# A change to a kernel

A Trainium2 kernel in raw Bass. Each change is traced through the code before it is run; then its result is given, and at the end why.

## The inputs

From the reference program:

~~~python
D_MODEL = 1024
BATCH = 1
SEQ = 512
DEPTH = 2
DEC_BATCH = 8
DEC_SEQ = 16
PAST_LEN = 256
CHUNK = 64
WINDOW = 128
WINDOW_CHUNKS = WINDOW // CHUNK
H_A = 8
KV_A = 2
G_A = H_A // KV_A
HD_A = 64
H_B = 8
Q_LORA = 384
KV_LORA = 256
NOPE_B = 64
ROPE_B = 32
HALF_B = ROPE_B // 2
V_B = 64
ROPE_THETA = 10000.0
N_BUCKETS = 32
MAX_DISTANCE = 128
D_FF = int(math.ceil(8 * D_MODEL / 3 / 256)) * 256
EPS = 1e-6
QBLOCK = 128
NEG = -1e30
SPLITS = [H_A * HD_A, KV_A * HD_A, KV_A * HD_A, Q_LORA, KV_LORA, ROPE_B, D_MODEL, D_MODEL]
D_IN = sum(SPLITS)
SPLIT_IDX = [int(i) for i in np.cumsum(SPLITS)[:-1]]
kernel_name = 'hybrid_swa_sink_mla_streaming_step'
_drawn_inputs = setup_inputs
def setup_inputs(seed: int = 0) -> dict:
    key = jax.random.key(seed)
    ks = jax.random.split(key, 24)
    def nrm(i, shape, scale):
        return jax.random.normal(ks[i], shape, jnp.float32) * scale
    wrows = min(WINDOW, PAST_LEN)
    return {
        'x_prompt': nrm(0, (BATCH, SEQ, D_MODEL), 1.0),
        'x_sample': nrm(1, (DEC_BATCH, DEC_SEQ, D_MODEL), 1.0),
        'cache_a_k': nrm(2, (DEPTH, DEC_BATCH, wrows, KV_A, HD_A), 1.0),
        'cache_a_v': nrm(3, (DEPTH, DEC_BATCH, wrows, KV_A, HD_A), 1.0),
        'cache_b_ckv': nrm(4, (DEPTH, DEC_BATCH, PAST_LEN, KV_LORA), 1.0),
        'cache_b_kpe': nrm(5, (DEPTH, DEC_BATCH, PAST_LEN, ROPE_B), 1.0),
        'rel_table': nrm(6, (N_BUCKETS, H_A), 0.5),
        'g_mix': 1.0 + nrm(7, (DEPTH, D_MODEL), 0.01),
        'w_in': nrm(8, (DEPTH, D_MODEL, D_IN), D_MODEL ** -0.5),
        'sink_a': nrm(9, (DEPTH, H_A), 0.5),
        'g_cq': 1.0 + nrm(10, (DEPTH, Q_LORA), 0.01),
        'w_uq': nrm(11, (DEPTH, Q_LORA, H_B * (NOPE_B + ROPE_B)), Q_LORA ** -0.5),
        'g_ckv': 1.0 + nrm(12, (DEPTH, KV_LORA), 0.01),
        'w_ukv': nrm(13, (DEPTH, KV_LORA, H_B * (NOPE_B + V_B)), KV_LORA ** -0.5),
        'w_oa': nrm(14, (DEPTH, H_A * HD_A, D_MODEL), (H_A * HD_A) ** -0.5),
        'w_ob': nrm(15, (DEPTH, H_B * V_B, D_MODEL), (H_B * V_B) ** -0.5),
        'w_out': nrm(16, (DEPTH, D_MODEL, D_MODEL), D_MODEL ** -0.5),
        'g_ffn': 1.0 + nrm(17, (DEPTH, D_MODEL), 0.01),
        'w_gate': nrm(18, (DEPTH, D_MODEL, D_FF), D_MODEL ** -0.5),
        'w_up': nrm(19, (DEPTH, D_MODEL, D_FF), D_MODEL ** -0.5),
        'w_down': nrm(20, (DEPTH, D_FF, D_MODEL), D_FF ** -0.5),
        'g_final': 1.0 + nrm(21, (D_MODEL,), 0.01),
    }
def setup_inputs(seed=0):
    import zlib
    import numpy as np
    out = dict(_drawn_inputs(seed))
    spreads = {}
    factors = {'g_mix': 5.52,
     'sink_a': 64.0,
     'g_cq': 8.0,
     'g_ckv': 5.74,
     'g_ffn': 5.419,
     'g_final': 30.078}
    for name, (base, spread) in spreads.items():
        noise = np.random.default_rng([zlib.crc32(name.encode()), seed]).standard_normal(out[name].shape)
        drawn = base * np.exp(spread * noise) if base else spread * noise
        out[name] = __import__('jax').numpy.asarray(drawn.astype(out[name].dtype))
    for name, factor in factors.items():
        out[name] = (out[name] * factor).astype(out[name].dtype)
    return out
~~~

## The kernel

This version passes the check below. Parts that the changes do not touch are left out, as marked.

~~~python
import math
from contextlib import ExitStack
import numpy as np
import concourse.bass as bass
from concourse import mybir
F32 = mybir.dt.float32
F32R = mybir.dt.float32r
ALU = mybir.AluOpType
ACT = mybir.ActivationFunctionType
AX = mybir.AxisListType
P = 128
D_MODEL, DEPTH = 1024, 2
SEQ, DEC_BATCH, DEC_SEQ, PAST = 512, 8, 16, 256
CHUNK, WINDOW = 64, 128
KV_A, G_A, HD_A = 2, 4, 64
H_B, NOPE, ROPE, V_B = 8, 64, 32, 64
Q_LORA, KV_LORA = 384, 256
D_FF = 2816
# ... lines 19 to 21 left out
T = SEQ + DEC_BATCH * DEC_SEQ
HALF = T // 2
KD = D_MODEL // P
KQ, KC = Q_LORA // P, KV_LORA // P
# ... lines 26 to 28 left out
SCALE_A, SCALE_B = HD_A**-0.5, QK_B**-0.5
SEEN = PAST - (PAST // CHUNK - 1) * CHUNK
KEYS_A = SEEN + DEC_SEQ
KEYS_B = PAST + DEC_SEQ
REL = 192
FF_PASSES = [8, 8, D_FF // P - 16]
N_IN = 12
GATES = 2 * KD
GATES_A = 1 + N_CHUNK // 2 + DEC_BATCH // 4
# ... lines 38 to 40 left out
UNIT_GB = UNIT_UKV + 2
UNIT_MERGE = UNIT_GB + GATES - GATES_A + 1
UNIT_OUT = UNIT_MERGE + KD
UNIT_FF = UNIT_OUT + KD
UNITS = UNIT_FF + sum(2 * n + KD for n in FF_PASSES)
# ... lines 46 to 49 left out
TILE_UV = TILE_UK + H_B // 2
TILE_MERGE = TILE_UV + N_QT
TILE_OUT = TILE_MERGE + 2 * KD
# ... lines 53 to 59 stand in the diff
O_SA, O_B = N_CHUNK, N_CHUNK + DEC_BATCH
O_SB = O_B + N_QT
O_GROUPS = O_SB + DEC_BATCH
# ... lines 63 to 75 left out
def gate_started(j):
    part = gate_part(j)
    return part[0] if part and part[1] == 0 else None
def gate_ended(j):
    part = gate_part(j)
# ... lines 81 to 87 left out
class Signal:
    def __init__(self, sem, per_layer, first=0):
        self.sem, self.per_layer, self.first, self.n, self.base = sem, per_layer, first, 0, None
    def layer(self, l):
        self.base, self.n = l * self.per_layer + self.first, 0
    def fire(self, ins):
# ... lines 94 to 99 stand in the diff
    def leave(self, times):
        assert self.n == self.at + self.each, (self.n - self.at, self.each)
        self.base, self.n = self.kept, self.at + self.each * times
    def done(self):
        assert self.n == self.per_layer, (self.n, self.per_layer)
def build(nc, io):
    with ExitStack() as ctx:
        base = (nc.sbuf_base + 31) // 32 * 32
        arena = [base]
        def at(name, shape, dt, offset):
            return nc.alloc_sbuf_tensor_at(name, shape, dt, offset=offset)
        def keep(name, shape, dt=F32):
            size = 4 * int(np.prod(shape[1:]))
            t = at(name, shape, dt, arena[0])
            arena[0] += (size + 31) // 32 * 32
            return t
        def sem(name):
            return ctx.enter_context(nc.semaphore(name))
        xT = keep("xT", [P, KD, T])
        h_hi, h_lo = keep("h_hi", [P, KD, T], F32R), keep("h_lo", [P, KD, T], F32R)
        w_raw = keep("w_raw", [P, 2, KD * P])
        w_hi, w_lo = keep("w_hi", [P, 2, KD * P], F32R), keep("w_lo", [P, 2, KD * P], F32R)
        ident, ones = keep("ident", [P, P]), keep("ones", [P, P])
        rope_cos, rope_sin, rope_sign = keep("rope_cos", [P, T]), keep("rope_sin", [P, T]), keep("rope_sign", [P, 1])
        rstd = keep("rstd", [P, T])
        rstd_off = arena[0]
        rstd_q, rstd_c = keep("rstd_q", [P, T]), keep("rstd_c", [P, T])
        sum_off = arena[0]
        sum_x, sum_c = keep("sum_x", [P, T]), keep("sum_c", [P, T])
        sq_off = arena[0]
        sq = keep("sq", [P, 2, T])
        bias_p, bias_s = keep("bias_p", [P, 4, WINDOW]), keep("bias_s", [P, KEYS_A])
        g_norm = keep("g_norm", [P, 2 * DEPTH + 1, KD])
        g_cq, g_ckv = keep("g_cq", [P, DEPTH, KQ]), keep("g_ckv", [P, DEPTH, KC])
        sink_p, sink_s = keep("sink_p", [P, DEPTH, 4]), keep("sink_s", [P, DEPTH, 1])
# ... lines 135 to 140 stand in the diff
        B0 = A0 + 8 * T * 4
        qB = at("qB", [P, H_B, T], F32, B0)
# ... lines 143 to 148 stand in the diff
        cvn = at("cvn", [DEC_SEQ, DEC_BATCH, KV_LORA], F32, B0)
        C0 = B0 + H_B * T * 4
        kB = at("kB", [QK_B, H_B, SEQ], F32, C0)
        cq_hi = at("cq_hi", [P, KQ, T], F32R, C0)
        cq_lo = at("cq_lo", [P, KQ, T], F32R, C0 + KQ * T * 4)
        cq_raw = at("cq_raw", [P, KQ, T], F32, A0 + 4 * T * 4)
# ... lines 155 to 179 left out
        end = I0 + 4 * KC * KEYS_B * 4
        assert end <= nc.sbuf_usable_end, (end, nc.sbuf_usable_end)
        mix_hi, mix_lo = at("mix_hi", [P, KD, T], F32R, A0), at("mix_lo", [P, KD, T], F32R, A0 + KD * T * 4)
# ... lines 183 to 188 stand in the diff
        rel_row = at("rel_row", [8, REL], F32, A0 + 64 + 4 * REL)
        acc = ctx.enter_context(nc.psum_tensor("acc", [P, 2, 2, 512], F32))
        psS = ctx.enter_context(nc.psum_tensor("psS", [P, 2, 512], F32))
        psU = ctx.enter_context(nc.psum_tensor("psU", [P, 2, 512], F32))
        psT, psO = psU[:, 0, :], psU[:, 1, :]
        bank = [psS[:, 0, :], psS[:, 1, :], psT, psO]
        const_loaded = sem("const_loaded")
        x_loaded = [sem(f"x_loaded{k}") for k in range(KD)]
        g_loaded = sem("g_norm_loaded")
        table_loaded = sem("table_loaded")
        consts_made = sem("consts_made")
        rel_done, rel_copied, rel_stored = sem("rel_done"), sem("rel_copied"), sem("rel_stored")
        bias_loaded = sem("bias_loaded")
        w_loaded = [sem("w_loaded0"), sem("w_loaded1")]
        s_w_hi, s_w_lo, w_started = sem("w_hi_made"), sem("w_lo_made"), sem("unit_started")
        acc_full, s_evac = sem("acc_full"), sem("evacuated")
        s_h, s_xsum, s_csum = sem("h_ready"), sem("xsum_ready"), sem("csum_ready")
        s_sq, s_warm = sem("squared"), sem("table_loaded_early")
        stat_done, s_sqrt = sem("stat_done"), sem("sqrt_done")
# ... lines 208 to 222 left out
        s_ohi, s_osplit = sem("o_hi_ready"), sem("o_split_ready")
        s_sig, s_mix, s_silu, s_act = sem("gate_tanh_done"), sem("mix_ready"), sem("silu_done"), sem("act_ready")
        gate_full, s_gate_evac = sem("gate_full"), sem("gate_evacuated")
# ... lines 226 to 231 stand in the diff
        def window_bank(s, g):
            return psS[:, g, :] if s == 0 else acc[:, 1, g, :]
        def score_bank(j):
            return psS[:, j % 2, :] if j % 4 < 2 else acc[:, 1, j % 2, :]
        def acc2(m):
            return acc[:, m % 2, :, 0:HALF]
        def two(ap):
            return ap.rearrange("p (a b) -> p a b", a=2)
        def free3(ap):
            return ap.rearrange("p (a b) -> p a b", b=P)
        def wait_alone(engine, sem_, value):
            engine.wait_ge(sem_, value)
            engine.sem_inc(waits_counted, 1)
        block = ctx.enter_context(nc.Block())
# ... lines 246 to 258 stand in the diff
                sp.dma_start(w_raw[:, slot, :], io["w"][n]).then_inc(w_loaded[slot], 16)
            def loads(l, first, count):
                with sp.Fori(0, count // 2) as i:
                    for s in range(2):
                        load(l * UNITS + i * 2 + (first + s), s)
            for n in range(2, AHEAD_RAW):
                load(n, n % 2)
            for name, t in (("g_cq", g_cq), ("g_ckv", g_ckv), ("sink_p", sink_p), ("sink_s", sink_s)):
                sp.dma_start(t[:, :, :], io[name]).then_inc(const_loaded, 16)
            sp.dma_start(ident[:, :], io["ident"]).then_inc(const_loaded, 16)
            for name, t in (("rope_cos", rope_cos), ("rope_sin", rope_sin), ("rope_sign", rope_sign)):
                sp.dma_start(t[:, :], io[name]).then_inc(const_loaded, 16)
            sp.wait_ge(rel_copied, 1)
            sp.dma_start(io["rel_rows"].rearrange("h (q r) -> h q r", r=REL),
                         rel_row[:, :].unsqueeze(1).to_broadcast([8, CHUNK, REL])).then_inc(rel_stored, 16)
            sp.wait_ge(rel_stored, 16)
            for h in range(8):
                bands = io["rel_rows"][h, CHUNK - 1:CHUNK - 1 + CHUNK * (REL - 1)].rearrange("(q r) -> q r", r=REL - 1)
                hh = h % 2
                sp.dma_start(bias_p[hh * CHUNK:(hh + 1) * CHUNK, h // 2, :], bands[:, 0:WINDOW]).then_inc(bias_loaded, 16)
# ... lines 279 to 285 stand in the diff
                sp.dma_start(va_c[0:SEEN, :, :], io["va_c"][l]).then_inc(acache_loaded, 16)
                loads(l, AHEAD_RAW + 4, N_IN - 6)
                def store_gate(g):
                    sp.wait_ge(s_sig, l * GATES + (g + 1))
                    sp.dma_start(io["gates"][l * GATES + g], gate[:, g % 2, :]).then_inc(gates_stored[g % 2], 16)
                for n in range(N_IN + 2, UNIT_UQ + 3):
# ... lines 292 to 294 left out
                    if n == N_IN + 6:
                        wait_alone(sp, s_kpe, l + 1)
                        sp.wait_ge(s_evac, l * TILES + (CREDIT + N_IN))
# ... lines 298 to 341 left out
                def gates_back(c):
# ... lines 343 to 346 left out
                    for q in range(2):
                        sp.wait_ge(gates_stored[q], l * (8 * GATES) + 16 * (c + 1))
                        sp.dma_start(tmp[2 * (c % 2) + q][:, :], io["gates"][l * GATES + (2 * c + q)]).then_inc(gates_in[c % 2], 16)
# ... lines 350 to 352 left out
                store_gate(GATES - 1)
                for c in range(2, KD):
# ... lines 355 to 385 stand in the diff
            sqr, sqt = Signal(s_sq, 5 + 2 * KD, KD), Signal(s_sqrt, 4)
            def high(l, k, i=None, each=0):
                slot, pair = k % 2, k // 2
                loaded = l * (16 * UNITS // 2) + 16 * (pair + 1)
                used = l * UNITS + k
                if i is not None:
                    loaded, used = loaded + i * (8 * each), used + i * each
                act.wait_ge(w_loaded[slot], loaded)
# ... lines 394 to 411 stand in the diff
            def exps(l, j, parts, width, src, with_sink):
                act.wait_ge(s_maxed, l * JOBS + (j + 1))
# ... lines 414 to 469 left out
            def jobs(l, first, last, exp, turn, out, lead):
                exp(l, first)
                for j in range(first, last):
# ... lines 473 to 483 left out
                    if gate_started(j) is not None:
                        high(l, gate_unit(gate_started(j)) + 1)
# ... lines 486 to 515 stand in the diff
                        act.activation(vwin[:, 4 * r:4 * r + 4, :], free3(bank[r]), ACT.Copy).then_inc(s_vprep_c, 1)
                    else:
                        act.activation(va_c[SEEN:KEYS_A, 4 * (r - 2):4 * (r - 1), :], free3(bank[r])[0:DEC_SEQ],
                                       ACT.Copy).then_inc(s_vprep_c, 1)
# ... lines 520 to 522 left out
                for t, (u, block_) in enumerate(UQ_AT):
                    if block_ == 0:
                        high(l, UNIT_UQ + u + 1)
                    if t >= 2:
                        act.wait_ge(acc_full, l * TILES + (TILE_UQ + t + 1))
                        act.activation(two(qB[0:NOPE, 2 * (t - 2) + 1, :]), acc2(t)[NOPE:P], ACT.Copy,
                                       scale=SCALE_B).then_inc(s_nope, 1)
# ... lines 530 to 568 left out
                unit, tile = UNIT_FF, TILE_FF
                for p, n in enumerate(FF_PASSES):
                    if p == 0:
# ... lines 572 to 574 left out
                        act.wait_ge(s_evac, l * TILES + (CREDIT + tile + 1))
                        act.activation(tmp[0][:, :], tmp[0][:, :], ACT.Silu).then_inc(s_silu, 1)
                        unit, tile, n = unit + 2, tile + 2, n - 1
                    with act.Fori(0, n) as i:
                        high(l, unit + 2, i, 2)
                        act.wait_ge(s_evac, l * TILES + i * 2 + (CREDIT + tile + 1))
                        act.activation(tmp[0][:, :], tmp[0][:, :], ACT.Silu).then_inc(s_silu, 1)
                        high(l, unit + 3, i, 2)
                    unit, tile = unit + 2 * n, tile + 2 * n
                    if p < len(FF_PASSES) - 1:
# ... lines 585 to 590 stand in the diff
                                high(l, unit + c + 2)
                            act.wait_ge(s_evac, l * TILES + (CREDIT + tile + c + 1))
                            if c >= 3:
                                act.wait_ge(s_h, l * 2 * KD + (2 * KD + c - 1))
                            sqr.fire(act.activation(sum_x[:, :] if c == 0 else sq[:, c % 2, :], xT[:, c, :], ACT.Square))
# ... lines 596 to 610 stand in the diff
                pe.wait_ge(s_w_lo, n + 1)
            def tile_free(m):
                pe.wait_ge(s_evac, m + 1)
            def reduce_sum(src, dst):
                for half in range(2):
                    last = pe.matmul(dst[:, half, 0:HALF], ones[:, :], src[:, half * HALF:(half + 1) * HALF],
                                     start=True, stop=True)
                last.then_inc(stat_done, 1)
            pe.wait_ge(table_loaded, 32)
            pe.matmul(psU[0:8, 0, 0:REL], table[:, :], onehot[:, :], start=True, stop=True).then_inc(rel_done, 1)
# ... lines 621 to 769 left out
            def pair(l, i, unit, tile_, hi, lo, n_k, last_wait=None):
                for s in range(2):
                    u, m = l * UNITS + (unit + s), l * TILES + (tile_ + s)
                    if i is not None:
                        u, m = u + i * 2, m + i * 2
                    unit_ready(u)
                    tile_free(m)
                    passes(tile_ + s, s, [(k, hi[:, k, :], lo[:, k, :]) for k in range(n_k)], True, last_wait)
            def first_pair(l, unit, tile_, h_seen, sums):
                for s in range(2):
                    unit_ready(l * UNITS + (unit + s))
                    tile_free(l * TILES + (tile_ + s))
                    for k in range(KD):
                        if s == 0 and k == KD - 2:
                            pe.wait_ge(s_xsum, sums)
                            reduce_sum(sum_x, psS)
                        if s == 0:
                            pe.wait_ge(s_h, h_seen + (k + 1))
                        for w, x, s0, s1 in ((w_hi, h_hi, k == 0, False), (w_hi, h_lo, False, False), (w_lo, h_hi, False, k == KD - 1)):
                            for half in range(2):
                                last = pe.matmul(acc[:, s, half, 0:HALF], w[:, s, k * P:(k + 1) * P],
                                                 x[:, k, half * HALF:(half + 1) * HALF], start=s0, stop=s1)
# ... lines 792 to 802 stand in the diff
                            last = pe.matmul(acc[:, m % 2, half, 0:HALF], w, x[:, half * HALF:(half + 1) * HALF],
                                             start=s0, stop=s1)
                            if starts:
# ... lines 806 to 824 stand in the diff
                for r in range(4):
                    for i in range(4):
                        if r < 2:
                            c = 4 * r + i
                            t0 = max(c - 1, 0) * CHUNK
                            last = pe.transpose(bank[r][:, i * P:(i + 1) * P], vT[:, t0:t0 + P], ident[:, :])
                        else:
                            t0 = SEQ + (4 * (r - 2) + i) * DEC_SEQ
                            last = pe.transpose(bank[r][0:DEC_SEQ, i * P:(i + 1) * P], vT[:, t0:t0 + DEC_SEQ], ident[:, :])
                    last.then_inc(s_vprep, 1)
                pe.wait_ge(s_evac, T0 + (CREDIT + N_IN - 1))
# ... lines 836 to 933 left out
                unit, tile_, seen = UNIT_FF, TILE_FF, 0
                for p, n in enumerate(FF_PASSES):
                    n_k, rest = n, n
                    if p == 0:
                        first_pair(l, unit, tile_, l * 2 * KD + KD, l * 2 + 2)
                        unit, tile_, rest = unit + 2, tile_ + 2, n - 1
                    with pe.Fori(0, rest) as i:
# ... lines 941 to 953 stand in the diff
            def signal(name, s, per, first=0):
                sig[name] = Signal(s, per, first)
                return sig[name]
            chain = signal("chain", dve_chain, N_CHAIN)
            evac = signal("evac", s_evac, TILES, CREDIT)
            hr = signal("h", s_h, 2 * KD, KD)
# ... lines 960 to 965 stand in the diff
            qr = signal("q", s_q, 2)
            newc = signal("newcols", s_newcols, DEC_BATCH)
# ... lines 968 to 974 left out
            def then(s, ins, alone=False):
                v = s.fire(ins)
                if alone:
                    wait_alone(dve, s.sem, v)
                else:
                    dve.wait_ge(s.sem, v)
            def fill(l, m):
                dve.wait_ge(acc_full, l * TILES + (m + 1))
# ... lines 983 to 985 left out
            dve.memset(ones[:, :], 1.0).then_inc(consts_made, 1)
            dve.wait_ge(consts_made, 2)
            for n in range(CREDIT):
                dve.memset(nm[:, 0, n:n + 1], 0.0).then_inc(s_evac, 1)
# ... lines 990 to 1009 stand in the diff
            dve.wait_ge(const_loaded, 16 * 8)
            def invert(l, k, t, alone=False):
                dve.wait_ge(s_sqrt, l * 4 + (k + 1))
                then(chain, dve.reciprocal(t[:, :], t[:, :]), alone)
            def add_square(l, k, i, total, s):
                dve.wait_ge(s_sq, l * (5 + 2 * KD) + (KD + k + 1))
                then(s, dve.tensor_tensor(total[:, :], total[:, :], sq[:, i % 2, :], ALU.add))
            def after(v):
                dve.wait_ge(dve_chain, v)
# ... lines 1019 to 1090 left out
            def jobs(l, first, last, step, lead):
                step(l, first, None)
                for j in range(first, last):
                    step(l, j + 1 if j + 1 < last else None, j)
                    if j == first:
                        gate_out(l, lead)
                    elif gate_ended(j - 1) is not None:
# ... lines 1098 to 1108 stand in the diff
                        add_square(l, j, j, sum_c, csum if j == KQ - 1 else chain)
                for j in range(KC):
# ... lines 1111 to 1215 left out
                for p, n in enumerate(FF_PASSES):
                    with dve.Fori(0, n) as i:
# ... lines 1218 to 1222 left out
                        dve.wait_ge(acc_full, l * TILES + i * 2 + (tile_ + 2))
                        then(evac, dve.tensor_tensor(two(tmp[1][:, :]), acc2(1), two(rstd[:, :]), ALU.mult))
                        dve.wait_ge(s_silu, l * (D_FF // P) + i + (silus + 1))
# ... lines 1226 to 1230 left out
                        for name in each:
                            sig[name].leave(n)
                    tile_, silus = tile_ + 2 * n, silus + n
# ... lines 1234 to 1256 stand in the diff
    exact = nb // 2
    n = np.abs(rel)
    nf = np.maximum(n, 1).astype(np.float32)
# ... lines 1260 to 1263 left out
def _rope_tables():
    pos = np.concatenate([np.arange(SEQ), np.tile(PAST + np.arange(DEC_SEQ), DEC_BATCH)]).astype(np.float32)
    half = ROPE // 2
    inv = np.float32(10000.0) ** (-np.arange(half, dtype=np.float32) / half)
    ang = (inv.astype(np.float32)[:, None] * pos[None, :]).astype(np.float32)
    cos, sin = np.tile(np.cos(ang), (H_B, 1)), np.tile(np.sin(ang), (H_B, 1))
    sign = np.ones((P, 1), np.float32)
# ... lines 1271 to 1277 stand in the diff
        n = l * UNITS
        wi = w_in[l].reshape(KD, P, -1)
# ... lines 1280 to 1295 left out
        half = ROPE // 2
        tiles = [wq[..., NOPE:NOPE + half], wq[..., NOPE + half:]] + [wq[:, :, h:h + 2, :NOPE] for h in range(0, H_B, 2)]
        for (u, first), w in zip(UQ_AT, tiles):
# ... lines 1299 to 1301 left out
        units[n] = wkv[..., :NOPE].transpose(1, 2, 0, 3, 4).reshape(P, KD, P)
# ... lines 1303 to 1320 left out
        for count in FF_PASSES:
# ... lines 1322 to 1333 left out
def kernel(x_prompt, x_sample, cache_a_k, cache_a_v, cache_b_ckv, cache_b_kpe, rel_table, g_mix, w_in, sink_a,
# ... lines 1335 to 1374 left out
    io = {k: nc.dram_tensor(f"in_{k}", v.shape, F32, kind="ExternalInput").ap() for k, v in arrays.items()}
    io |= {k: nc.dram_tensor(f"out_{k}", v, F32, kind="ExternalOutput").ap() for k, v in outs.items()}
    io["rel_rows"] = nc.dram_tensor("rel_rows", (8, CHUNK * REL), F32, kind="Internal").ap()
    io["turned"] = nc.dram_tensor("turned", (DEPTH, 2, P, T), F32, kind="Internal").ap()
    io["gates"] = nc.dram_tensor("gates", (DEPTH * GATES, P, T), F32, kind="Internal").ap()
# ... lines 1380 to 1392 left out
        res.append((p_, np.concatenate([o_, s_], axis=2).reshape(DEPTH, DEC_BATCH, WINDOW, KV_A, HD_A)))
# ... lines 1394 to 1396 left out
    return tuple(np.ascontiguousarray(v) for v in (
        y_p, y_s, res[0][0], res[1][0], parts[0][0], parts[1][0], res[0][1], res[1][1], parts[0][1], parts[1][1]))
~~~

## The check

Each version is built for the chip and then run in the instruction-level simulator with its race detector on. The run must end, and the outputs must be finite and agree with the reference within bounds. A version can fail by a data race, a semaphore race, a deadlock, NaN or inf, wrong values, a read of memory that it has not written, or a refusal by the build. The simulator fills memory that was never written with NaN and refuses most reads of bytes that still belong to an earlier tile. The race detector takes semaphore waits and drains, with what follows from them, as order. Queue order serves between TensorE's matmuls and transposes, except in the row-tile case below; on another engine it does not order a compute instruction's write after an earlier compute instruction's read, whatever the distance. It also counts as data races, when nothing orders them, two engines on one PSUM bank and 32-partition quadrant, reads included; two matmuls from different row tiles of one tiling mode into one bank and quadrant; and two Pool instructions in which different Q7 cores both read or both write the same 16 partitions, the cores being counted from each operand's start partition. A wait on an engine's compute instruction covers its earlier compute instructions. Most reads of SBUF or PSUM bytes last written under another tensor's name are refused, padding included.

## Change 1, to the kernel above

~~~diff
--- before.py
+++ after.py
@@ -53,7 +53,10 @@
 TILE_FF = TILE_OUT + KD
 TILES = TILE_FF + sum(2 * n + KD for n in FF_PASSES)
 AHEAD_RAW, AHEAD_HI = 4, 2
-POOL_Y = (2, 5, 7)
+LEAD = 3
+CUT = 2 * P
+POOL_Y = (2, 5)
+DVE_Y = ((0, 2), (3, 5), (6, 7), (7, 8))
 CREDIT = 2
 J_A, J_SA, J_B, J_SB = 0, N_CHUNK, N_CHUNK + DEC_BATCH, N_CHUNK + DEC_BATCH + N_QT * H_B
 JOBS = J_SB + DEC_BATCH
@@ -94,6 +97,8 @@
         ins.then_inc(self.sem, 1)
         self.n += 1
         return (self.base if self.base is not None else 0) + self.n
+    def skip(self, n):
+        self.n += n
     def enter(self, i, each):
         self.kept, self.each, self.at = self.base, each, self.n
         self.base = self.base + i * each
@@ -135,6 +140,7 @@
         eps, warm = keep("eps", [P, 1]), keep("warm", [P, 1])
         nm, sd = keep("nm", [P, 2, 4]), keep("sd", [P, 2, 4])
         den, se, rd = keep("den", [P, 2, 4]), keep("se", [P, 2, 4]), keep("rd", [P, 2, 4])
+        rstd5 = keep("rstd5", [P, T // P])
         A0 = arena[0]
         o_all = at("o_all", [P, 8, T], F32, A0)
         oaT, obT = o_all[:, 0:4, :], o_all[:, 4:8, :]
@@ -143,6 +149,7 @@
         qA = at("qA", [P, 4 * T], F32, B0)
         qA_p = qA[:, 0:4 * SEQ].rearrange("p (c j q) -> p c j q", j=4, q=CHUNK)
         qA_s = qA[:, 4 * SEQ:4 * T].rearrange("p (b j q) -> p b j q", j=4, q=DEC_SEQ)
+        sq_all = at("sq_all", [P, KD, T], F32, B0)
         kT = at("kT", [P, T], F32, B0 + 16 * T)
         vT = at("vT", [P, T], F32, B0 + 20 * T)
         vwin = at("vwin", [P, N_CHUNK, P], F32, B0 + 24 * T)
@@ -183,6 +190,7 @@
         o_hi = at("o_hi", [P, 8, T], F32R, A0 + 2 * KD * T * 4)
         o_lo = at("o_lo", [P, 8, T], F32R, A0 + 3 * KD * T * 4)
         assert A0 + 4 * KD * T * 4 <= H0
+        diag = at("diag", [P, T], F32, A0 + 2 * KD * T * 4)
         act_hi, act_lo = at("act_hi", [P, KD, T], F32R, A0), at("act_lo", [P, KD, T], F32R, A0 + KD * T * 4)
         table = at("table", [N_BUCKETS, 8], F32, A0)
         onehot = at("onehot", [N_BUCKETS, REL], F32, A0 + 64)
@@ -226,6 +234,11 @@
         gates_stored = [sem("gates_stored0"), sem("gates_stored1")]
         gates_in = [sem("gates_back0"), sem("gates_back1")]
         s_y, s_y_pool, s_xg = sem("y_ready"), sem("y_ready_pool"), sem("x_times_g")
+        s_hhi, s_cq_scaled = sem("h_hi_ready"), sem("cq_scaled")
+        s_part, s_last, s_final_add, s_final_sq = sem("part_full"), sem("last_x"), sem("final_added"), sem("final_squared")
+        s_tokens, s_tok_root, s_tok_inv = sem("token_sums"), sem("token_roots"), sem("token_rstd")
+        s_diag, s_spread_rstd = sem("diag_ready"), sem("rstd_spread")
+        s_spread_again, spread_copied = sem("rstd_spread_again"), sem("rstd_copied")
         dve_chain = sem("dve_chain")
         waits_counted = sem("waits_counted")
         cache_out, new_out, y_out = sem("cache_rows_out"), sem("new_rows_out"), sem("y_out")
@@ -246,13 +259,12 @@
         @block.sync
         def _(sp):
             sp.dma_start(w_raw[:, 0, :], io["w"][0]).then_inc(w_loaded[0], 16)
+            sp.dma_start(g_norm[:, :, :], io["g_norm"]).then_inc(g_loaded, 16)
+            sp.dma_start(w_raw[:, 1, :], io["w"][1]).then_inc(w_loaded[1], 16)
+            for k in range(KD // 2, KD):
+                sp.dma_start(xT[:, k, :], io["xT"][:, k, :]).then_inc(x_loaded[k], 16)
             sp.dma_start(table[:, :], io["rel_table"]).then_inc(table_loaded, 16)
             sp.dma_start(onehot[:, :], io["onehot"]).then_inc(table_loaded, 16)
-            sp.dma_start(g_norm[:, :, :], io["g_norm"]).then_inc(g_loaded, 16)
-            for k in range(KD):
-                sp.dma_start(xT[:, k, :], io["xT"][:, k, :]).then_inc(x_loaded[k], 16)
-                if k == 3:
-                    sp.dma_start(w_raw[:, 1, :], io["w"][1]).then_inc(w_loaded[1], 16)
             def load(n, slot):
                 sp.wait_ge(s_w_hi, n - 1)
                 sp.wait_ge(s_w_lo, n - 1)
@@ -279,7 +291,7 @@
                 sp.dma_start(bias_s[h * DEC_SEQ:(h + 1) * DEC_SEQ, :], bands[0:DEC_SEQ, 0:KEYS_A]).then_inc(bias_loaded, 16)
             sp.dma_start(io["old_k"], io["cache_k"][:, DEC_SEQ:, :]).then_inc(cache_out, 16)
             sp.dma_start(io["old_v"], io["cache_v"][:, DEC_SEQ:, :]).then_inc(cache_out, 16)
-            with sp.Fori(0, DEPTH) as l:
+            for l in range(DEPTH):
                 loads(l, AHEAD_RAW, 4)
                 sp.wait_ge(s_evac, l * TILES + (CREDIT + 1))
                 sp.dma_start(ka_c[:, :, :], io["ka_c"][l]).then_inc(acache_loaded, 16)
@@ -355,31 +367,24 @@
                     load(l * UNITS + (UNIT_MERGE + 1 + c), (1 + c) % 2)
                     gates_back(c)
                 load(l * UNITS + (UNIT_MERGE + 1 + KD), 1)
-                loads(l, UNIT_MERGE + 2 + KD, UNITS + AHEAD_RAW - UNIT_MERGE - 2 - KD)
-            for k in range(KD):
-                if k in POOL_Y:
-                    sp.wait_ge(s_y_pool, POOL_Y.index(k) + 1)
-                else:
-                    sp.wait_ge(s_y, k + 1 - sum(j < k for j in POOL_Y))
-                sp.dma_start(io["yT"][:, k, :], xT[:, k, :]).then_inc(y_out, 16)
-            sp.wait_ge(y_out, 16 * KD)
+                loads(l, UNIT_MERGE + 2 + KD, UNITS + (AHEAD_RAW if l < DEPTH - 1 else 0) - UNIT_MERGE - 2 - KD)
+            for n, (a, b) in enumerate(DVE_Y):
+                sp.wait_ge(s_y, n + 1)
+                sp.dma_start(io["yT"][:, a:b, :], xT[:, a:b, :]).then_inc(y_out, 16)
+            sp.wait_ge(y_out, 16 * (len(DVE_Y) + len(POOL_Y)))
             sp.wait_ge(new_out, 4 * 16 * DEPTH)
             sp.wait_ge(cache_out, 32)
         @block.gpsimd
         def _(pool):
             pool.memset(eps[:, :], EPS).then_inc(consts_made, 1)
-            for s in range(2):
-                pool.wait_ge(s_w_hi, s + 1)
-                pool.tensor_tensor(w_lo[:, s, :], w_raw[:, s, :], w_hi[:, s, :], ALU.subtract).then_inc(s_w_lo, 1)
-            with pool.Fori(0, (DEPTH * UNITS + AHEAD_HI) // 2 - 1) as i:
+            with pool.Fori(0, DEPTH * UNITS // 2 - 1) as i:
                 for s in range(2):
                     pool.wait_ge(s_w_hi, i * 2 + (s + 3))
                     pool.wait_ge(w_started, i * 2 + (s + 2))
                     pool.tensor_tensor(w_lo[:, s, :], w_raw[:, s, :], w_hi[:, s, :], ALU.subtract).then_inc(s_w_lo, 1)
-            pool.wait_ge(s_sqrt, DEPTH * 4 + 1)
-            pool.wait_ge(dve_chain, PROLOGUE_CHAIN + DEPTH * N_CHAIN + 1)
+            pool.wait_ge(s_xg, KD)
+            pool.wait_ge(spread_copied, 1)
             for n, k in enumerate(POOL_Y):
-                pool.wait_ge(s_xg, n + 1)
                 pool.tensor_tensor(xT[:, k, :], xT[:, k, :], rstd[:, :], ALU.mult).then_inc(s_y_pool, 1)
         @block.scalar
         def _(act):
@@ -394,18 +399,29 @@
                 act.wait_ge(w_started, used)
                 act.activation(w_hi[:, slot, :], w_raw[:, slot, :], ACT.Copy).then_inc(s_w_hi, 1)
             def root(l, k, src, dst, n):
+                if l * 4 + k > 0:
+                    act.wait_ge(s_warm, l * 4 + k)
                 act.activation(warm[:, :], eps[:, :], ACT.Sqrt).then_inc(s_warm, 1)
                 act.wait_ge(stat_done, l * 4 + (k + 1))
                 sqt.fire(act.activation(two(dst[:, :]), src[:, :, 0:HALF], ACT.Sqrt, bias=eps[:, 0:1], scale=1.0 / n))
+            for k in range(KD // 2):
+                act.dma_start(xT[:, k, :], io["xT"][:, k, :]).then_inc(x_loaded[k], 16)
+            def first_hi(n):
+                act.wait_ge(w_loaded[n], 16)
+                act.activation(w_hi[:, n, :], w_raw[:, n, :], ACT.Copy).then_inc(s_w_hi, 1)
+            def first_square(k):
+                act.activation(sq_all[:, k, :], xT[:, k, :], ACT.Square).then_inc(s_sq, 1)
+            first_hi(0)
+            act.wait_ge(g_loaded, 16)
             for k in range(KD):
-                if k in (0, 4):
-                    n = k // 4
-                    act.wait_ge(w_loaded[n], 16)
-                    act.activation(w_hi[:, n, :], w_raw[:, n, :], ACT.Copy).then_inc(s_w_hi, 1)
+                if k == LEAD:
+                    first_hi(1)
                 act.wait_ge(x_loaded[k], 16)
-                if k >= 3:
-                    act.wait_ge(s_h, k - 1)
-                act.activation(sum_x[:, :] if k == 0 else sq[:, k % 2, :], xT[:, k, :], ACT.Square).then_inc(s_sq, 1)
+                act.activation(h_hi[:, k, :], xT[:, k, :], ACT.Copy, scale=g_norm[:, 0, k:k + 1]).then_inc(s_hhi, 1)
+                if k >= 4:
+                    first_square(k - 4)
+            for k in range(KD - 4, KD):
+                first_square(k)
             act.wait_ge(rel_done, 1)
             act.activation(rel_row[:, :], psU[0:8, 0, 0:REL], ACT.Copy).then_inc(rel_copied, 1)
             act.wait_ge(consts_made, 2)
@@ -486,30 +502,38 @@
                 out(l, last - 1)
                 if gate_ended(last - 1) is not None:
                     sigmoid(l, gate_ended(last - 1))
-            with act.Fori(0, DEPTH) as l:
+            for l in range(DEPTH):
                 sqr.layer(l)
                 sqt.layer(l)
                 for m in range(N_IN):
                     if m == 0:
+                        act.wait_ge(acc_full, l * TILES + 1)
+                        high(l, AHEAD_HI)
+                        for j in range(2):
+                            act.wait_ge(acc_full, l * TILES + (j + 1))
+                            act.activation(two(cq_raw[:, j, :]), acc2(j), ACT.Copy).then_inc(s_evac, 1)
                         root(l, 0, psS, rstd, D_MODEL)
                     elif m == 1:
                         high(l, m + AHEAD_HI)
-                        act.wait_ge(s_evac, l * TILES + (CREDIT + 1))
+                        act.wait_ge(s_cq_scaled, l * 2 + 1)
                         sqr.fire(act.activation(sum_c[:, :], cq_raw[:, 0, :], ACT.Square))
                     elif m in (2, 3):
-                        act.wait_ge(s_evac, l * TILES + (CREDIT + m))
+                        if m == 2:
+                            act.wait_ge(s_cq_scaled, l * 2 + 2)
+                        else:
+                            act.wait_ge(s_evac, l * TILES + (CREDIT + m))
                         sqr.fire(act.activation(sq[:, (m - 1) % 2, :], cq_raw[:, m - 1, :], ACT.Square))
                     elif m == 4:
                         act.wait_ge(stat_done, l * 4 + 2)
                     if m in (4, 5):
                         act.wait_ge(s_evac, l * TILES + (CREDIT + m))
                         sqr.fire(act.activation(sum_c[:, :] if m == 4 else sq[:, 1, :], ckvT[:, m - 4, :], ACT.Square))
-                    if m != 1 and m < N_IN - 1:
+                    if m == 6:
+                        root(l, 2, psU, rstd_c, KV_LORA)
+                    if 1 < m < N_IN - 1:
                         high(l, m + AHEAD_HI)
-                    if m == 5:
+                    if m == 4:
                         root(l, 1, psS, rstd_q, Q_LORA)
-                    elif m == 6:
-                        root(l, 2, psU, rstd_c, KV_LORA)
                 for r in range(4):
                     act.wait_ge(s_vprep, l * 4 + (r + 1))
                     if r < 2:
@@ -585,6 +609,24 @@
                         with act.Fori(0, KD // 2) as i:
                             high(l, unit + 2, i, 2)
                             high(l, unit + 3, i, 2)
+                    elif l == DEPTH - 1:
+                        act.wait_ge(s_warm, DEPTH * 4)
+                        act.activation(warm[:, :], eps[:, :], ACT.Sqrt).then_inc(s_warm, 1)
+                        for c in range(KD):
+                            if c < KD - 2:
+                                high(l, unit + c + 2)
+                            for n, (t0, t1) in enumerate([(0, T)] if c < KD - 1 else [(0, CUT), (CUT, T)]):
+                                if c < KD - 1:
+                                    act.wait_ge(s_evac, l * TILES + (CREDIT + tile + c + 1))
+                                else:
+                                    act.wait_ge(s_last, n + 1)
+                                if c >= 3 and n == 0:
+                                    act.wait_ge(s_final_add, c - 2)
+                                act.activation(sum_x[:, t0:t1] if c == 0 else sq[:, c % 2, t0:t1], xT[:, c, t0:t1],
+                                               ACT.Square).then_inc(s_final_sq, 1)
+                            if c < KD - 1:
+                                act.activation(xT[:, c, :], xT[:, c, :], ACT.Copy,
+                                               scale=g_norm[:, 2 * DEPTH, c:c + 1]).then_inc(s_xg, 1)
                     else:
                         for c in range(KD):
                             if c < KD - 1:
@@ -596,15 +638,17 @@
                         high(l, unit + KD + 1)
                     unit, tile = unit + KD, tile + KD
                 assert unit == UNITS and tile == TILES
-                sqr.done()
-                sqt.done()
-            act.activation(warm[:, :], eps[:, :], ACT.Sqrt).then_inc(s_warm, 1)
-            act.wait_ge(stat_done, DEPTH * 4 + 1)
-            act.activation(two(rstd[:, :]), psS[:, :, 0:HALF], ACT.Sqrt, bias=eps[:, 0:1],
-                           scale=1.0 / D_MODEL).then_inc(s_sqrt, 1)
-            act.wait_ge(s_h, DEPTH * 2 * KD + KD)
-            for k in POOL_Y:
-                act.activation(xT[:, k, :], xT[:, k, :], ACT.Copy, scale=g_norm[:, 2 * DEPTH, k:k + 1]).then_inc(s_xg, 1)
+                if l < DEPTH - 1:
+                    sqr.done()
+                    sqt.done()
+            act.wait_ge(s_tokens, 1)
+            act.activation(rstd5[:, :], psU[:, 1, 0:T // P], ACT.Sqrt, bias=eps[:, 0:1], scale=1.0 / D_MODEL).then_inc(s_tok_root, 1)
+            act.activation(xT[:, KD - 1, :], xT[:, KD - 1, :], ACT.Copy, scale=g_norm[:, 2 * DEPTH, KD - 1:KD]).then_inc(s_xg, 1)
+            act.wait_ge(s_spread_again, 1)
+            act.activation(two(rstd[:, :]), acc2(0), ACT.Copy).then_inc(spread_copied, 1)
+            for n, k in enumerate(POOL_Y):
+                act.wait_ge(s_y_pool, n + 1)
+                act.dma_start(io["yT"][:, k, :], xT[:, k, :]).then_inc(y_out, 16)
         @block.tensor
         def _(pe):
             def unit_ready(n):
@@ -792,11 +836,49 @@
                                 if s0 and half == 0:
                                     last.then_inc(w_started, 1)
                     last.then_inc(acc_full, 1)
-            def passes(m, slot, blocks, starts, last_wait=None):
+            def lead_block(l, s, k, h_seen):
+                if k == 0:
+                    unit_ready(l * UNITS + s)
+                    tile_free(l * TILES + s)
+                if s == 0:
+                    pe.wait_ge(s_h, h_seen + (k + 1))
+                for w, x, s0, s1 in ((w_hi, h_hi, k == 0, False), (w_hi, h_lo, False, False), (w_lo, h_hi, False, k == KD - 1)):
+                    for half in range(2):
+                        last = pe.matmul(acc[:, s, half, 0:HALF], w[:, s, k * P:(k + 1) * P],
+                                         x[:, k, half * HALF:(half + 1) * HALF], start=s0, stop=s1)
+                        if s0 and half == 0:
+                            last.then_inc(w_started, 1)
+                if k == KD - 1:
+                    last.then_inc(acc_full, 1)
+            def lead_pair(l, h_seen):
+                for k in range(KD + LEAD):
+                    if k < KD:
+                        lead_block(l, 0, k, h_seen)
+                    if k >= LEAD:
+                        lead_block(l, 1, k - LEAD, h_seen)
+            def sum_of_x(l):
+                pe.wait_ge(s_xsum, l * 2 + 1)
+                reduce_sum(sum_x, psS)
+            def sum_of_cq(l):
+                pe.wait_ge(s_csum, l * 2 + 1)
+                pe.wait_ge(s_sqrt, l * 4 + 1)
+                reduce_sum(sum_c, psS)
+            def sum_of_ckv(l):
+                pe.wait_ge(s_csum, l * 2 + 2)
+                pe.wait_ge(rel_copied, 1)
+                reduce_sum(sum_c, psU)
+            def in_tile(l, m, between=None):
+                unit_ready(l * UNITS + m)
+                tile_free(l * TILES + m)
+                passes(m, m % 2, [(k, h_hi[:, k, :], h_lo[:, k, :]) for k in range(KD)], True, None,
+                       None if between is None else lambda: between(l))
+            def passes(m, slot, blocks, starts, last_wait=None, between=None):
                 for a, (bi, xh, xl) in enumerate(blocks):
                     final = a == len(blocks) - 1
                     if last_wait is not None and final:
                         pe.wait_ge(*last_wait)
+                    if between is not None and a == len(blocks) // 2:
+                        between()
                     whi, wlo = w_hi[:, slot, bi * P:(bi + 1) * P], w_lo[:, slot, bi * P:(bi + 1) * P]
                     for w, x, s0, s1 in ((whi, xh, a == 0, False), (whi, xl, False, False), (wlo, xh, False, final)):
                         for half in range(2):
@@ -806,19 +888,32 @@
                                 last.then_inc(w_started, 1)
                                 starts = False
                 last.then_inc(acc_full, 1)
-            with pe.Fori(0, DEPTH) as l:
+            def last_tiles(l, unit, tile_, n_k):
+                u, m = l * UNITS + unit, l * TILES + tile_
+                unit_ready(u)
+                tile_free(m)
+                passes(tile_, unit % 2, [(k, act_hi[:, k, :], act_lo[:, k, :]) for k in range(n_k)], True)
+                unit_ready(u + 1)
+                tile_free(m + 1)
+                s = (unit + 1) % 2
+                for part, (t0, t1) in enumerate([(0, CUT), (CUT, T)]):
+                    for k in range(n_k):
+                        whi, wlo = w_hi[:, s, k * P:(k + 1) * P], w_lo[:, s, k * P:(k + 1) * P]
+                        for w, x, s0, s1 in ((whi, act_hi, k == 0, False), (whi, act_lo, False, False),
+                                             (wlo, act_hi, False, k == n_k - 1)):
+                            last = pe.matmul(acc[:, (tile_ + 1) % 2, part, 0:t1 - t0], w, x[:, k, t0:t1], start=s0, stop=s1)
+                    last.then_inc(s_part, 1)
+            for l in range(DEPTH):
                 T0 = l * TILES
-                first_pair(l, 0, 0, l * 2 * KD, l * 2 + 1)
-                pair(l, None, 2, 2, h_hi, h_lo, KD)
-                pe.wait_ge(s_csum, l * 2 + 1)
-                pe.wait_ge(s_sqrt, l * 4 + 1)
-                reduce_sum(sum_c, psS)
-                pair(l, None, 4, 4, h_hi, h_lo, KD)
-                pe.wait_ge(s_csum, l * 2 + 2)
-                pe.wait_ge(rel_copied, 1)
-                reduce_sum(sum_c, psU)
-                with pe.Fori(0, 3) as i:
-                    pair(l, i, 6, 6, h_hi, h_lo, KD)
+                lead_pair(l, l * 2 * KD)
+                in_tile(l, 2, sum_of_x)
+                in_tile(l, 3)
+                in_tile(l, 4, sum_of_cq)
+                in_tile(l, 5)
+                in_tile(l, 6, sum_of_ckv)
+                in_tile(l, 7)
+                with pe.Fori(0, 2) as i:
+                    pair(l, i, 8, 8, h_hi, h_lo, KD)
                 pe.wait_ge(s_evac, T0 + (CREDIT + KQ + KC + 3))
                 pe.wait_ge(s_sqrt, l * 4 + 3)
                 pe.wait_ge(const_loaded, 16 * 8)
@@ -941,13 +1036,33 @@
                         pair(l, i, unit, tile_, h_hi, h_lo, KD)
                     unit, tile_, seen = unit + 2 * rest, tile_ + 2 * rest, seen + n
                     wait_alone(pe, s_act, l * (D_FF // P) + (seen - 1))
-                    with pe.Fori(0, KD // 2) as i:
-                        pair(l, i, unit, tile_, act_hi, act_lo, n_k, (s_act, l * (D_FF // P) + seen))
+                    seen_all = (s_act, l * (D_FF // P) + seen)
+                    if l < DEPTH - 1 or p < len(FF_PASSES) - 1:
+                        with pe.Fori(0, KD // 2) as i:
+                            pair(l, i, unit, tile_, act_hi, act_lo, n_k, seen_all)
+                    else:
+                        with pe.Fori(0, KD // 2 - 1) as i:
+                            pair(l, i, unit, tile_, act_hi, act_lo, n_k, seen_all)
+                        last_tiles(l, unit + KD - 2, tile_ + KD - 2, n_k)
                     unit, tile_ = unit + KD, tile_ + KD
                 assert unit == UNITS and tile_ == TILES
-            pe.wait_ge(s_xsum, DEPTH * 2 + 1)
-            reduce_sum(sum_x, psS)
-            pe.matmul(psU[:, 0, 0:P], ones[:, :], ident[:, :], start=True, stop=True).then_inc(w_started, 1)
+            def token_sums(src, first, last_, start, stop):
+                for j in range(first, last_):
+                    out = pe.matmul(psU[:, 1, j:j + 1], src[:, j * P:(j + 1) * P], ones[:, 0:1], start=start and j == first,
+                                    stop=stop, skip_group_check=True)
+                return out
+            pe.wait_ge(s_final_add, KD - 2)
+            token_sums(sum_x, 0, T // P, True, False)
+            pe.wait_ge(s_final_sq, KD)
+            token_sums(sq[:, (KD - 1) % 2, :], 0, CUT // P, False, True)
+            pe.wait_ge(s_final_sq, KD + 1)
+            token_sums(sq[:, (KD - 1) % 2, :], CUT // P, T // P, False, True).then_inc(s_tokens, 1)
+            pe.wait_ge(s_diag, 1)
+            for copy_, s in ((psS, s_spread_rstd), (acc[:, 0], s_spread_again)):
+                for half in range(2):
+                    last = pe.matmul(copy_[:, half, 0:HALF], ones[:, :], diag[:, half * HALF:(half + 1) * HALF],
+                                     start=True, stop=True)
+                last.then_inc(s, 1)
         @block.vector
         def _(dve):
             sig = {}
@@ -960,6 +1075,7 @@
             xsum = signal("xsum", s_xsum, 2, 1)
             csum = signal("csum", s_csum, 2)
             cqr = signal("cq", s_cq, KQ)
+            cqs = signal("cqs", s_cq_scaled, 2)
             ckr = signal("ckv", s_ckv, KC)
             csp = signal("csplit", s_csplit, KC)
             kpr = signal("kpe", s_kpe, 1)
@@ -990,20 +1106,28 @@
                 dve.wait_ge(s_evac, n + 1)
             dve.wait_ge(g_loaded, 16)
             count = 0
+            def first_lo(n):
+                dve.wait_ge(s_w_hi, n + 1)
+                dve.tensor_tensor(w_lo[:, n, :], w_raw[:, n, :], w_hi[:, n, :], ALU.subtract).then_inc(s_w_lo, 1)
+            def first_add(k):
+                dve.wait_ge(s_sq, k + 1)
+                if k > 1:
+                    dve.wait_ge(dve_chain, k - 1)
+                a = dve.tensor_tensor(sum_x[:, :], sq_all[:, 0, :] if k == 1 else sum_x[:, :], sq_all[:, k, :], ALU.add)
+                a.then_inc(s_xsum if k == KD - 1 else dve_chain, 1)
+            first_lo(0)
             for k in range(KD):
-                dve.wait_ge(x_loaded[k], 16)
-                dve.tensor_scalar(h_hi[:, k, :], xT[:, k, :], g_norm[:, 0, k:k + 1], None, ALU.mult).then_inc(dve_chain, 1)
-                count += 1
-                dve.wait_ge(dve_chain, count)
-                if k > 0:
-                    dve.wait_ge(s_sq, k + 1)
-                    a = dve.tensor_tensor(sum_x[:, :], sum_x[:, :], sq[:, k % 2, :], ALU.add)
-                    a.then_inc(s_xsum if k == KD - 1 else dve_chain, 1)
-                    if k < KD - 1:
-                        count += 1
-                        dve.wait_ge(dve_chain, count)
+                if k == LEAD:
+                    first_lo(1)
+                dve.wait_ge(s_hhi, k + 1)
                 dve.scalar_tensor_tensor(h_lo[:, k, :], xT[:, k, :], g_norm[:, 0, k:k + 1], h_hi[:, k, :],
                                          ALU.mult, ALU.subtract).then_inc(s_h, 1)
+                if k >= 6:
+                    first_add(k - 5)
+                    count += 1
+            for k in range(3, KD):
+                first_add(k)
+                count += k < KD - 1
             dve.wait_ge(s_h, KD)
             assert count == PROLOGUE_CHAIN
             chain.first = count
@@ -1098,11 +1222,31 @@
                         gate_out(l, gate_ended(j - 1))
                 if gate_ended(last - 1) is not None:
                     gate_out(l, gate_ended(last - 1))
-            with dve.Fori(0, DEPTH) as l:
+            def final(l, tile_):
+                for c in range(KD):
+                    if c < KD - 1:
+                        fill(l, tile_ + c)
+                        then(evac, dve.tensor_tensor(two(xT[:, c, :]), acc2(tile_ + c), two(xT[:, c, :]), ALU.add))
+                        if c > 0:
+                            dve.wait_ge(s_final_sq, c + 1)
+                            dve.tensor_tensor(sum_x[:, :], sum_x[:, :], sq[:, c % 2, :], ALU.add).then_inc(s_final_add, 1)
+                            dve.wait_ge(s_final_add, c)
+                    else:
+                        for part, (t0, t1) in enumerate([(0, CUT), (CUT, T)]):
+                            dve.wait_ge(s_part, part + 1)
+                            dve.tensor_tensor(xT[:, c, t0:t1], acc[:, (tile_ + c) % 2, part, 0:t1 - t0], xT[:, c, t0:t1],
+                                              ALU.add).then_inc(s_last, 1)
+            for l in range(DEPTH):
                 for s in sig.values():
                     s.layer(l)
                 invert(l, 0, rstd)
-                for j in range(KQ):
+                evac.skip(2)
+                for j in range(2):
+                    dve.wait_ge(s_evac, l * TILES + (CREDIT + j + 1))
+                    then(cqs, dve.tensor_tensor(cq_raw[:, j, :], cq_raw[:, j, :], rstd[:, :], ALU.mult))
+                    if j > 0:
+                        add_square(l, j, j, sum_c, chain)
+                for j in range(2, KQ):
                     fill(l, j)
                     then(evac, dve.tensor_tensor(two(cq_raw[:, j, :]), acc2(j), two(rstd[:, :]), ALU.mult))
                     if j > 0:
@@ -1234,23 +1378,28 @@
                     if p < len(FF_PASSES) - 1:
                         for c in range(KD):
                             residual(c, tile_ + c, None, None)
+                    elif l == DEPTH - 1:
+                        final(l, tile_)
                     else:
                         for c in range(KD):
                             residual(c, tile_ + c, 5 + KD + c, g_norm[:, l * 2 + 2, c:c + 1])
                     tile_ += KD
                 assert tile_ == TILES
                 for name, s in sig.items():
-                    assert s.n == s.per_layer, (name, s.n, s.per_layer)
-            dve.wait_ge(s_sqrt, DEPTH * 4 + 1)
-            end_ = chain.first + DEPTH * N_CHAIN
-            dve.reciprocal(rstd[:, :], rstd[:, :]).then_inc(dve_chain, 1)
-            dve.wait_ge(dve_chain, end_ + 1)
-            for k in range(KD):
-                if k not in POOL_Y:
-                    dve.scalar_tensor_tensor(xT[:, k, :], xT[:, k, :], g_norm[:, 2 * DEPTH, k:k + 1], rstd[:, :],
-                                             ALU.mult, ALU.mult).then_inc(s_y, 1)
+                    assert l == DEPTH - 1 or s.n == s.per_layer, (name, s.n, s.per_layer)
+            dve.wait_ge(s_tok_root, 1)
+            dve.reciprocal(rstd5[:, :], rstd5[:, :]).then_inc(s_tok_inv, 1)
+            dve.wait_ge(s_tok_inv, 1)
+            dve.tensor_tensor(free3(diag[:, :]), ident[:, :].unsqueeze(1).to_broadcast([P, T // P, P]),
+                              rstd5[:, :].unsqueeze(2).to_broadcast([P, T // P, P]), ALU.mult).then_inc(s_diag, 1)
+            dve.wait_ge(s_spread_rstd, 1)
+            dve.wait_ge(s_xg, KD)
+            for a, b in DVE_Y:
+                for k in range(a, b):
+                    last = dve.tensor_tensor(two(xT[:, k, :]), two(xT[:, k, :]), psS[:, :, 0:HALF], ALU.mult)
+                last.then_inc(s_y, 1)
 N_CHAIN = 281
-PROLOGUE_CHAIN = 2 * KD - 2
+PROLOGUE_CHAIN = KD - 2
 def _rel_onehot():
     rel = np.arange(REL) - (WINDOW - 1)
     nb = N_BUCKETS // 2
@@ -1271,7 +1420,7 @@
     sign[6 * half:7 * half] = -1
     return cos, sin * sign, (sign * SCALE_B).astype(np.float32)
 def _weight_units(w_in, w_uq, w_ukv, w_oa, w_ob, w_out, w_gate, w_up, w_down):
-    units = np.zeros((DEPTH * UNITS + AHEAD_RAW, P, KD, P), np.float32)
+    units = np.zeros((DEPTH * UNITS, P, KD, P), np.float32)
     cut = np.cumsum([0, 512, 128, 128, Q_LORA, KV_LORA, ROPE, D_MODEL, D_MODEL])
     swap = np.r_[ROPE // 2:ROPE, 0:ROPE // 2]
     for l in range(DEPTH):
~~~

### Trace

1. Hunks in order.
- Constants: `LEAD = 3`, `CUT = 256`, `POOL_Y = (2, 5)`, `DVE_Y`.
- `Signal.skip`.
- New tensors: `rstd5`, `sq_all` at `B0`, `diag` at `A0 + 2*KD*T*4`. New semaphores for the prologue and the tail.
- SP: load order, `l` unrolled, y stores; no padding units in the last layer.
- Pool: the first two `w_lo` go; y multiply for two k.
- ACT: x DMAs, `h_hi` copies, squares into `sq_all`; evacuates tiles 0 and 1; roots moved; new final pass with in-place scaling of `xT`; tail.
- PE: `lead_pair`, `in_tile` with sums inside tiles, `last_tiles`, `token_sums`, spread matmuls.
- DVE: prologue, `cqs`, `final`, tail. Host: fewer units.

2. New tensor space. `sq_all` takes 8*640*4 = 20480 bytes, exactly the span from `B0` to `C0 = B0 + H_B*T*4`. It is written by ACT under its own name before `first_add` reads it. `diag` takes 2560 bytes at A0+40960, which is `C0`; DVE writes it before PE reads it, and those bytes were last in use for `o_hi` or cq data, long before. The place of `ka_c` is left out, so its overlap is not decided. `rstd5` adds 32 bytes.

3. Prologue counts. ACT fires `s_hhi` 8 times and `s_sq` 8 times (squares 0..3 at k = 4..7, then 4..7). DVE runs `first_add(1)` at k = 6 and `first_add(2)` at k = 7, count 2; then k = 3..7 adds four more, count 6 = `KD - 2`. `first_add(7)` waits for chain 6 and fires `s_xsum`. The asserted count holds, and ACT here waits only for DMAs, so no cycle arises.

4. Can Pool overwrite `w_lo` slot 0 while tile 0 still reads it? In `lead_pair` unit 1 starts at k = 3, so `w_started` reaches 2 with tile 0 half done, and Pool's `w_started` wait no longer protects the slot. Pool also waits `s_w_hi` >= 3, fired by `high(l, AHEAD_HI)`, which now follows `act.wait_ge(acc_full, l * TILES + 1)`. Tile 0 is then complete. Unit 3 needs `w_started` 3, after the whole lead pair. This closes.

5. `s_w_lo` and `s_evac` now have two incrementers each. Pool's first increment follows `acc_full` 1, which follows PE's `unit_ready(1)` (`pe.wait_ge(s_w_lo, n + 1)`, value 2), so both DVE increments come first. For `s_evac`, ACT's two follow `acc_full` of tile 0, and by then PE has passed `tile_free` for tile 1, which needs all earlier evacuations. DVE's next comes after `dve.wait_ge(s_evac, l * TILES + (CREDIT + j + 1))`, with `evac.skip(2)` keeping the count. Both are ordered.

6. Is there a deadlock through the moved sums? Tile 2 needs unit 2 and evacuation 3, both issued by ACT before `root(l, 0, ...)`. `sum_of_x` in its middle gives `stat_done` 1, then the root, the inverse, and `s_cq_scaled`. ACT at m = 3 issues `high(l, 5)`, which needs unit 4 started; that precedes the middle of tile 4, where `sum_of_cq` gives `stat_done` 2. At m = 6 the root waits for the sum in tile 6, whose unit came from m = 4 and whose bank needs tile 4 evacuated. No printed wait closes a cycle.

7. `root` repeats a write of `warm`; the added `act.wait_ge(s_warm, l * 4 + k)` orders consecutive writes, and the last layer uses `DEPTH * 4` = 8. Closed.

8. Final pass, PE. `last_tiles` writes part 0 as 256 columns and part 1 as 384, one bank each. DVE reads part 0 only after `s_part` 1, while PE writes the other bank. No `w_started` is fired for the last unit; its readers need only the unit before it. Legal and matched.

9. Final pass, ACT, c = 0: `act.activation(sum_x[:, t0:t1] ..., xT[:, c, t0:t1], ACT.Square).then_inc(s_final_sq, 1)` reads `xT[:, 0, 0:640]`. The next ACT instruction is `act.activation(xT[:, c, :], xT[:, c, :], ACT.Copy, scale=...).then_inc(s_xg, 1)`, which writes the same 2560 bytes per partition. Does a wait lie between them? None is printed: the `for n` body ends with the Square, and under `if c < KD - 1` comes the Copy directly. The waits before the Square (`s_evac`, `s_final_add`) concern earlier work and cannot cover the Square itself.

10. Could queue order serve? The Trainium skill's page on PSUM calls the ScalarE queue strict FIFO, and its ScalarE page says back-to-back ACTIVATEs overlap by about 93 ns. Issue order is thus not completion. The check states that on an engine other than TensorE queue order does not order a write after an earlier read, whatever the distance. The pair in step 9 is exactly that.

11. Other trips. At c = 3 the Square reads `xT[:, 3, :]` after `s_final_add` 1, then the Copy overwrites it, again without a wait on `s_final_sq`. It recurs for c = 0..6. At c = 7 the Copy comes after `act.wait_ge(s_tokens, 1)`; PE fires that after `pe.wait_ge(s_final_sq, KD + 1)`, so that one is ordered. The removed code had cover too: its in-place Copies followed `act.wait_ge(s_h, DEPTH * 2 * KD + KD)`, a DVE count that depends on the squares.

12. Tail. `s_final_sq` reaches 7 + 2 = 9 = `KD + 1`, and `s_final_add` reaches 6 = `KD - 2`. `token_sums` clears the `psU[:, 1]` bits once, overwrites columns 0..4, then adds. `s_xg` reaches 7 + 1 = 8 before DVE and Pool multiply. The y indices of `DVE_Y` and `POOL_Y` cover 0..7, and `y_out` gets six DMAs as awaited. The spread matmuls write `psS` and `acc[:, 0]` after `s_diag`, which follows all evacuations. These close.

13. Weighing. Counts, banks and shapes check out, and the values would be right if ACT ran in order. One fault remains: the in-place Copy of `xT[:, c, :]` after its Square on the ScalarE queue, unordered for seven chunks and on every schedule. The forecast is a data race reported in the last layer's final pass, first at c = 0.

Verdict before the run: it fails with a data race (chance of passing: 10 in 100).

### Result

The version passed the check. It also gave the right result on a Trainium2 chip.

## Why change 1 passed

A near version failed with a data race:

~~~text
PsumBankConflict: PSUM bank conflict (core 0): DVE READ(psS) and the earlier Activation READ(psS) both use PSUM bank 4, partitions 0-31, and nothing orders them: the earlier instruction is Activation instruction #849 and engine DVE is only synchronized with Activation instructions through #848.
Prior Instruction I-2469 : ACT Activation wait:S[rstd_spread]>=1 out=[dt.float32@rstd_60_set:[[640, 128], [1, 640]]] in=[dt.float32@psS_set:[[1024, 128], [512, 2], [1, 320]], 0, 1, 0] func=ActivationFunctionType.Copy  update:S[rstd_copied]++1
[cut]
~~~

From that version to this one:

~~~diff
--- before.py
+++ after.py
@@ -238,5 +238,6 @@
         s_part, s_last, s_final_add, s_final_sq = sem("part_full"), sem("last_x"), sem("final_added"), sem("final_squared")
         s_tokens, s_tok_root, s_tok_inv = sem("token_sums"), sem("token_roots"), sem("token_rstd")
-        s_diag, s_spread_rstd, spread_copied = sem("diag_ready"), sem("rstd_spread"), sem("rstd_copied")
+        s_diag, s_spread_rstd = sem("diag_ready"), sem("rstd_spread")
+        s_spread_again, spread_copied = sem("rstd_spread_again"), sem("rstd_copied")
         dve_chain = sem("dve_chain")
         waits_counted = sem("waits_counted")
@@ -644,6 +645,6 @@
             act.activation(rstd5[:, :], psU[:, 1, 0:T // P], ACT.Sqrt, bias=eps[:, 0:1], scale=1.0 / D_MODEL).then_inc(s_tok_root, 1)
             act.activation(xT[:, KD - 1, :], xT[:, KD - 1, :], ACT.Copy, scale=g_norm[:, 2 * DEPTH, KD - 1:KD]).then_inc(s_xg, 1)
-            act.wait_ge(s_spread_rstd, 1)
-            act.activation(two(rstd[:, :]), psS[:, :, 0:HALF], ACT.Copy).then_inc(spread_copied, 1)
+            act.wait_ge(s_spread_again, 1)
+            act.activation(two(rstd[:, :]), acc2(0), ACT.Copy).then_inc(spread_copied, 1)
             for n, k in enumerate(POOL_Y):
                 act.wait_ge(s_y_pool, n + 1)
@@ -1058,7 +1059,9 @@
             token_sums(sq[:, (KD - 1) % 2, :], CUT // P, T // P, False, True).then_inc(s_tokens, 1)
             pe.wait_ge(s_diag, 1)
-            for half in range(2):
-                last = pe.matmul(psS[:, half, 0:HALF], ones[:, :], diag[:, half * HALF:(half + 1) * HALF], start=True, stop=True)
-            last.then_inc(s_spread_rstd, 1)
+            for copy_, s in ((psS, s_spread_rstd), (acc[:, 0], s_spread_again)):
+                for half in range(2):
+                    last = pe.matmul(copy_[:, half, 0:HALF], ones[:, :], diag[:, half * HALF:(half + 1) * HALF],
+                                     start=True, stop=True)
+                last.then_inc(s, 1)
         @block.vector
         def _(dve):
~~~

The tail could most easily break where `rstd`, spread by PE into PSUM, has two readers with no order between them. DVE multiplies from `psS[:, :, 0:HALF]`, while ACT copies `rstd` out for Pool.

The near version let both read `psS`. Its message names ACT instruction #849, the Copy from `psS_set`, and a DVE read of bank 4, partitions 0-31. DVE was synchronized only through #848, likely the last `s_xg` Copy, which `dve.wait_ge(s_xg, KD)` covers.

The rule comes from the check and the message: two engines on one bank and quadrant, reads included. The Trainium skill's PSUM page agrees: ScalarE-read with VectorE-read raised the collision in 20 of 20 executes.

Here PE makes a second copy in `acc[:, 0]`, and `act.activation(two(rstd[:, :]), acc2(0), ACT.Copy)` reads that after `s_spread_again`. ACT and DVE therefore use different banks. Earlier DVE reads of `acc` precede `s_diag`, which PE awaits.

The Square followed by the in-place Copy on `xT` drew no report. No printed wait separates them. Likely the checker accepts this pair because both instructions, on one engine, read the same range, the second in place; no message says so. Read literally, the check's write-after-read sentence leaves this pair unordered, yet this run reported none.

The trace in hindsight. Step 10 went wrong in its conclusion, and step 13 built on it. Steps 9 and 11 are right that no wait stands between the Square and `act.activation(xT[:, c, :], xT[:, c, :], ACT.Copy,`. Step 10 took the check's sentence to settle that the pair is a reported race, and step 13 made it one "on every schedule"; the run reported none.

The printed code shows adjacent ScalarE instructions that read the identical range in identical order, the second in place, on a queue that the Trainium skill calls strict FIFO. The 93 ns overlap does not by itself show that a later write passes an earlier read. That weighed against certainty, though the check's sentence, read literally, pointed the other way. The passing version still has the pair.

Step 12 is right that the tail closes, but it left out the deciding check. It checked when PE writes `psS` and `acc[:, 0]`, but never paired their readers, ACT and DVE, by bank. Its counts (9, 6, 8 and six DMAs) recount correctly.

To carry over. When a PSUM result gains a second reader on another engine, pair the readers by bank and quadrant, and look for either a wait or separate banks. Do not call an in-place ScalarE write after a ScalarE read of the same range a certain race from overlap alone.
